# A change to a kernel

A Trainium2 kernel in raw Bass. Each change is traced through the code before it is run; then its result is given, and at the end why.

## The inputs

From the reference program:

~~~python
D_MODEL = 1024
BATCH = 1
SEQ = 512
DEPTH = 2
MEM_LEN = 256
D_FF = 2816
CONV_CH = 256
CONV_W = 31
SC_CH = 256
SC_W = 3
N_HEADS = 8
HEAD_DIM = 64
ATT_W = N_HEADS * HEAD_DIM
IDX_HEADS = 4
IDX_DIM = 64
TOPK_MAX = 256
Q_BLOCK = 128
ROPE_THETA = 10000.0
XA_HEADS = 4
XA_DIM = D_MODEL // XA_HEADS
MIX_W = CONV_CH + SC_CH + ATT_W
SPLIT_SIZES = (CONV_CH, CONV_CH,
               SC_CH, SC_CH, SC_CH,
               ATT_W, ATT_W, ATT_W,
               IDX_HEADS * IDX_DIM, IDX_DIM, IDX_HEADS)
N_IN = sum(SPLIT_SIZES)
SPLIT_POINTS = tuple(int(v) for v in np.cumsum(SPLIT_SIZES)[:-1])
IDX_SCALE = (IDX_HEADS ** -0.5) * (IDX_DIM ** -0.5)
EPS = 1e-6
MLA_HEADS = 4
MLA_NOPE = 128
MLA_ROPE = 64
MLA_V = 128
MLA_Q_RANK = 384
MLA_KV_RANK = 256
MLA_ROPE_BASE = 10000.0
GLA_HEADS = 4
GLA_DK = 32
GLA_DV = 64
GLA_GATE_RANK = 16
GLA_GATE_NORM = 16.0
GLA_CHUNK = 64
RET_HEADS = 4
RET_DK = 32
RET_DV = 64
RET_CHUNK = 64
RET_ROPE_BASE = 10000.0
D_IN = sum(IN_SIZES)
def setup_inputs(seed=0):
    out = dict(first_inputs(seed))
    for name, value in second_inputs(seed + 1).items():
        if name != "x":
            out[name + "_2"] = value
    return out
def setup_inputs(seed=0):
    import zlib
    import numpy as np
    out = dict(_drawn_inputs(seed))
    spreads = {}
    factors = {'ffn1_norm': 3.982,
     'conf_ln_g': 4.667,
     'conf_ln_b': 3.669,
     'xa_norm': 8.0,
     'mem_norm': 8.0,
     'ffn2_norm': 3.561,
     'final_norm': 3.674,
     'mla_q_norm_2': 6.896,
     'mla_out_norm_2': 9.217,
     'gla_b_gate_2': 8.0,
     'gla_out_norm_2': 21.883,
     'ret_out_norm_2': 33.301,
     'ffn_norm_2': 3.228,
     'ffn_conv_b_2': 4.66,
     'final_norm_2': 21.581}
    for name, (base, spread) in spreads.items():
        noise = np.random.default_rng([zlib.crc32(name.encode()), seed]).standard_normal(out[name].shape)
        drawn = base * np.exp(spread * noise) if base else spread * noise
        out[name] = __import__('jax').numpy.asarray(drawn.astype(out[name].dtype))
    for name, factor in factors.items():
        out[name] = (out[name] * factor).astype(out[name].dtype)
    return out
~~~

## The kernel

This version passes the check below. Parts that the changes do not touch are left out, as marked.

~~~python
import numpy as np
import concourse.bass as bass
from concourse import mybir
F32 = mybir.dt.float32
F32R = mybir.dt.float32r
I32 = mybir.dt.int32
U8 = mybir.dt.uint8
ACT = mybir.ActivationFunctionType
ALU = mybir.AluOpType
AXX = mybir.AxisListType.X
P = 128
S = 512
T = S // P
# ... lines 14 to 43 left out
LEAD = 2
# ... lines 45 to 53 left out
        self.sem, self.per_layer, self.lead = sem, per_layer, lead
# ... lines 55 to 61 left out
def program(nc, x_in, mem_in, pos_in, par1, par2, convpar, consts, masks, gate_w,
# ... lines 63 to 95 left out
    p2 = place("params2", [NPAR2])
# ... lines 97 to 99 left out
    hf = place("scaled", [2, S])
# ... lines 101 to 167 left out
    cq_hi = place("cq_hi", [3, S], F32R)
    cq_lo = place("cq_lo", [3, S], F32R)
    ck_hi = place("ck_hi", [2, S], F32R)
    ck_lo = place("ck_lo", [2, S], F32R)
# ... lines 172 to 199 left out
    vgr = place("vgr", [T, S])
    pair_at = top[0]
    pair = place("pair", [len(BLOCKS), MH, P])
    cq = place("c_q", [3, S], at=pair_at)
    ckv = place("c_kv", [2, S], at=pair_at + 3 * S * 4)
# ... lines 205 to 224 left out
    bank = [banks[:, i, :] for i in range(8)]
# ... lines 226 to 241 left out
    class NormSems:
# ... lines 243 to 248 left out
        scaled = sig("norm_scaled", 0)
        hi = sig("norm_hi", 0, LEAD)
        lo = sig("norm_lo", 0, LEAD)
    class Norm:
        def __init__(self, k, norms, tiles_before, parts_before, per_norms=0, per_tiles=0, tiles=T):
# ... lines 254 to 260 left out
            self.scaled = Signal(NormSems.scaled.sem, per_tiles, tiles_before)
# ... lines 262 to 267 left out
    attnorm, cqnorm, cknorm, ffn3norm = [
        Norm(k, 2 + 4 * L + i, 2 * KD + N1 * L + before, N1 * L + before, 4, N2)
        for i, (k, before) in enumerate([(KD, 0), (3, KD), (2, KD + 3), (KD, KD + 5)])]
# ... lines 271 to 337 left out
    z_ev = sig("z_evicted", 15, LEAD)
    vz_ev = sig("vz_evicted", T)
# ... lines 340 to 364 left out
    QN0, KN0, MO0, GB0, GO0, RO0, FN0 = KD, KD + 3, KD + 5, KD + 9, KD + 10, KD + 12, KD + 14
# ... lines 366 to 418 left out
    def norm_act_squares(act, n, l, src, ready, width=S):
        for k in range(n.k):
            ready(act, k)
            act.wait_ge(n.sum.sem, n.sum(l, max(k - 1, 0)))
            act.activation(sq[:, k % 2, 0:width], src(k), ACT.Square).then_inc(n.sq.sem, 1)
    def norm_act_root(act, n, l):
        act.wait_ge(n.inv.sem, n.inv(l, 2))
        act.activation(st[:, 2, 0:n.tiles], st[:, 1, 0:n.tiles], ACT.Sqrt).then_inc(n.rstd.sem, 1)
    def norm_act_hi(act, n, l, hi_dst, width=S):
        for k in range(n.k):
            act.wait_ge(n.scaled.sem, n.scaled(l, k + 1))
            act.activation(hi_dst(k), hf[:, k % 2, 0:width], ACT.Copy).then_inc(n.hi.sem, 1)
# ... lines 431 to 447 left out
    def norm_dve_inverse(v, n, l):
        v.wait_ge(n.spread.sem, n.spread(l, 1))
        v.tensor_scalar(st[:, 0, 0:n.tiles], bank[6][:, 0:n.tiles], 1.0 / (n.k * P), 1e-6, ALU.mult, ALU.add)\
            .then_inc(n.inv.sem, 1)
        v.wait_ge(n.inv.sem, n.inv(l, 1))
        v.reciprocal(st[:, 1, 0:n.tiles], st[:, 0, 0:n.tiles]).then_inc(n.inv.sem, 1)
# ... lines 454 to 460 left out
    def norm_dve_diagonals(v, n, l):
        v.wait_ge(n.rstd.sem, n.rstd(l, 1))
        refine_root(v, st[:, 2, 0:n.tiles], st[:, 0, 0:n.tiles], st[:, 1, 0:n.tiles], n.inv.sem, n.inv(l, 2))
        for t in range(n.tiles):
            last = v.tensor_scalar(dg[:, 0, t, :], ident[:, :], st[:, 2, t:t + 1], None, ALU.mult)
        last.then_inc(n.dg.sem, 1)
    def norm_dve_scale(v, n, l, src, gain, hi_dst, lo_dst, plain_dst=None, width=S):
        v.wait_ge(n.spread.sem, n.spread(l, 2))
        def lo(k):
            v.wait_ge(n.hi.sem, n.hi(l, k + 1))
            v.tensor_tensor(lo_dst(k), hf[:, k % 2, 0:width], f32(hi_dst(k)), ALU.subtract).then_inc(n.lo.sem, 1)
        for k in range(n.k):
            if plain_dst is None:
                v.wait_ge(n.lo.sem, n.lo(l, max(k - 1, 0)))
            out = hf[:, k % 2, 0:width] if plain_dst is None else plain_dst(k)
            if gain is None:
                v.tensor_tensor(out, src(k), bank[7][:, 0:width], ALU.mult).then_inc(n.scaled.sem, 1)
            else:
                v.scalar_tensor_tensor(out, src(k), gain(k), bank[7][:, 0:width], ALU.mult, ALU.mult)\
                    .then_inc(n.scaled.sem, 1)
            if plain_dst is None and k >= 1:
                lo(k - 1)
        if plain_dst is None:
            lo(n.k - 1)
    def norm_pe_totals(pe, n, l):
        pe.wait_ge(n.sum.sem, n.sum(l, n.k))
        for t in range(n.tiles):
            mm = pe.matmul(bank[6][:, t:t + 1], ssum[:, t * P:(t + 1) * P], ones[:, 0:1], start=True, stop=True)
        mm.then_inc(n.spread.sem, 1)
    def norm_pe_spread(pe, n, l):
        pe.wait_ge(n.dg.sem, n.dg(l, 1))
        for t in range(n.tiles):
            mm = pe.matmul(bank[7][:, t * P:(t + 1) * P], ones[:, :], dg[:, 0, t, :], start=True, stop=True)
        mm.then_inc(n.spread.sem, 1)
    def norm_act(act, n, l, src, ready, hi_dst=None, width=S):
        norm_act_squares(act, n, l, src, ready, width)
        norm_act_root(act, n, l)
        if hi_dst is not None:
            norm_act_hi(act, n, l, hi_dst, width)
    def norm_dve(v, n, l, src, gain, hi_dst=None, lo_dst=None, plain_dst=None, width=S):
        norm_dve_inverse(v, n, l)
        norm_dve_diagonals(v, n, l)
        norm_dve_scale(v, n, l, src, gain, hi_dst, lo_dst, plain_dst, width)
    def norm_pe(pe, n, l):
        norm_pe_totals(pe, n, l)
        norm_pe_spread(pe, n, l)
# ... lines 507 to 522 left out
    def products_done(eng, ch):
        eng.wait_ge(Ring.done, ch.n + 1 + LEAD)
    def ffn_pe(pe, f, l, at):
        norm_pe(pe, f.norm, l)
# ... lines 527 to 547 left out
    def ffn_act(act, f, l, at, ready, conv):
        norm_act(act, f.norm, l, x_tile, ready, hh_tile)
        with act.Fori(0, KF // 2) as i:
            for s in range(2):
                tile = i * 2 + s
                if conv:
                    products_done(act, at(0, tile))
# ... lines 555 to 559 left out
                else:
                    products_done(act, at(0, tile))
# ... lines 562 to 564 left out
                act.activation(ah[:, bass.ds(tile, 1), :], af[:, s, :], ACT.Copy).then_inc(f.act_hi.sem, 1)
    def ffn_dve(v, f, l, at, gain, conv, half, next_norm, next_l):
        norm_dve(v, f.norm, l, x_tile, gain, hh_tile, hl_tile)
        with v.Fori(0, KF // 2) as i:
            for s in range(2):
# ... lines 570 to 576 left out
                products_done(v, at(1, tile))
# ... lines 578 to 583 left out
        def add(d):
            products_done(v, at(2 * KF + 1, d))
# ... lines 586 to 607 left out
    def attention_act(act, a, l, scale, unmasked_banks, key_tiles, t_hi, emit_y):
        for s in range(a.items + AHEAD + LAG + 2):
# ... lines 610 to 618 left out
            if AHEAD <= s < a.items + AHEAD:
# ... lines 620 to 624 left out
                act.activation(t_hi[h % 2][:, 0:n, t * P:(t + 1) * P],
                               bank[2 + i % 2][:, 0:n * P].rearrange("p (n q) -> p n q", n=n), ACT.Copy)\
# ... lines 627 to 637 left out
                v.wait_ge(a.score.sem, a.score(l, s + 1))
                gate(v, 2 + s % 4)
                if bias_of is None:
                    v.tensor_reduce(small[:, s % 4, 0:1], scores, AXX, ALU.max).then_inc(a.max.sem, 1)
                else:
                    v.tensor_tensor_reduce(probs[:, s % 4, 0:n], scores, bias_of(s % T), 1.0, TAKEN,
                                           ALU.add, ALU.max, small[:, s % 4, 0:1]).then_inc(a.max.sem, 1)
                v.wait_ge(a.max.sem, a.max(l, s + 1))
                v.tensor_scalar(small[:, s % 4, 1:2], small[:, s % 4, 0:1], -scale, None, ALU.mult)\
                    .then_inc(a.neg.sem, 1)
            if 1 <= s <= a.items:
                i = s - 1
                n = key_tiles(i % T) * P
                v.wait_ge(a.exp.sem, a.exp(l, i + 1))
                v.reciprocal(small[:, i % 4, 3:4], small[:, i % 4, 2:3]).then_inc(a.inv.sem, 1)
                v.wait_ge(a.inv.sem, a.inv(l, i + 1))
                v.tensor_scalar(probs[:, i % 4, 0:n], probs[:, i % 4, 0:n], small[:, i % 4, 3:4], None, ALU.mult)\
                    .then_inc(a.prob.sem, 1)
            if AHEAD + 1 <= s <= a.items + AHEAD:
                i = s - AHEAD - 1
                h, t = i // T, i % T
                n = key_tiles(t)
                v.wait_ge(a.pt_hi.sem, a.pt_hi(l, i + 1))
                v.tensor_tensor(t_lo[h % 2][:, 0:n, t * P:(t + 1) * P],
                                bank[2 + i % 2][:, 0:n * P].rearrange("p (n q) -> p n q", n=n),
                                f32(t_hi[h % 2][:, 0:n, t * P:(t + 1) * P]), ALU.subtract).then_inc(a.pt_lo.sem, 1)
            if emit_y is not None and s >= T + AHEAD + LAG + 2 and (s - AHEAD - LAG - 2) % T == 0:
                emit_y((s - AHEAD - LAG - 2) // T - 1)
    def causal_tiles(t):
        return t + 1
    def at1(l):
        return lambda c, i=0: Chunk(0, C1, l, c, i)
    def mid_chunk(l, m):
# ... lines 671 to 677 stand in the diff
    def head_rows(h):
        return slice(64 * (h % 2), 64 * (h % 2) + 64)
    def dsa_bias(t):
        return bias[:, BIAS_AT[t]:BIAS_AT[t] + (t + 1) * P]
    def kv_bank(i):
        return bank[2 + i % 2] if i < 8 else bank[(4, 5, 2, 3)[i - 8]]
    def kv_parts(i):
        if i < 8:
            return km_hi[:, i, :], km_lo[:, i, :], M
        half, mt = (i - 8) // 2, (i - 8) % 2
        return vm_hi[:, mt, half * S:(half + 1) * S], vm_lo[:, mt, half * S:(half + 1) * S], S
    def kv_chunk(l, i):
        return mid_chunk(l, MEMK_CHUNK + i if i < 8 else MEMV_CHUNK + 4 * ((i - 8) // 2) + 3)
    def mix1_pe(pe, l):
        norm_pe(pe, mixnorm, l)
        def tile(j, ready=None):
            ch = mid_chunk(l, tile_chunk(j))
            landed(pe, ch)
            pe.wait_ge(evicted.sem, evicted(l, j - 1))
            column_tile(pe, ch, bank[j % 2][:, :], KD, hh_tile, hl_tile).then_inc(Ring.done, 1)
        ch = at1(l)(60)
        landed(pe, ch)
        for k in range(KD):
            pe.wait_ge(mixnorm.lo.sem, mixnorm.lo(l, k + 1))
            mm = mm3(pe, bank[4][0:IDXH, :], wh[:, ch.slot, 4 * k:4 * k + 4], wl[:, ch.slot, 4 * k:4 * k + 4],
                     hh[:, k, :], hl[:, k, :], k == 0, k == KD - 1)
        mm.then_inc(Ring.done, 1)
        for j in range(2):
            tile(j)
        pe.wait_ge(widx_row_s.sem, widx_row_s(l, 1))
        for t in range(T):
            mm = pe.matmul(bank[5][:, 4 * t:4 * t + 4], widx_row[0:IDXH, t * P:(t + 1) * P], ident[0:IDXH, 0:IDXH],
                           start=True, stop=True)
        mm.then_inc(widx_ps.sem, 1)
        for j in range(2, SHORT_TILE):
            tile(j)
            if j == LN_MEAN:
# ... lines 715 to 718 left out
            if j == LN_VAR:
# ... lines 720 to 769 left out
    def xat_pe(pe, l):
# ... lines 771 to 779 left out
        norm_pe_totals(pe, xanorm, l)
        for i in range(4, 8):
            mem_key(i)
        norm_pe_spread(pe, xanorm, l)
# ... lines 784 to 824 left out
    def mix1_act(act, l):
        norm_act(act, mixnorm, l, x_tile, lambda a, k: a.wait_ge(ffn1.x.sem, ffn1.x(l, k + 1)), hh_tile)
        products_done(act, at1(l)(60))
        act.activation(widx_row[0:IDXH, :], bank[4][0:IDXH, :], ACT.Copy, scale=IDX_SCALE).then_inc(widx_row_s.sem, 1)
        def evict(j):
            products_done(act, mid_chunk(l, tile_chunk(j)))
            rotary = j - IDX_TILE if IDX_TILE <= j < SHORT_TILE else None
            if rotary is None:
                n = j if j < IDX_TILE else j - SHORT_TILE + 4
                dst = (aval, asig, cgate, bh, bgate)[n // 2][:, n % 2, :]
            elif rotary < 3:
                dst = ix_raw[:, rotary, :]
            else:
                dst = qk_raw[:, rotary - 3, :]
            func = ACT.Sigmoid if j in (2, 3) else ACT.Copy
            act.activation(dst, bank[j % 2][:, :], func).then_inc(evicted.sem, 1)
            if rotary is not None:
                act.wait_ge(evicted.sem, evicted(l, j + 1))
                swapped = ix_swap[:, rotary, :] if rotary < 3 else qk_swap[:, rotary - 3, :]
                swap_halves(act, swapped, dst, 32, swap1[rotary].sem)
        for j in range(3):
            evict(j)
        act.wait_ge(widx_ps.sem, widx_ps(l, 1))
        act.activation(widx_tok[:, :], bank[5][:, 0:16], ACT.Copy).then_inc(widx_tok_s.sem, 1)
        for j in range(3, SHORT_TILE):
            evict(j)
            if j == LN_MEAN + 1:
# ... lines 852 to 866 left out
        products_done(act, mid_chunk(l, V_CHUNK + 3))
        for t in range(T):
            act.activation(v_hi[:, t, :], bank[4 + t][:, :], ACT.Copy).then_inc(v_hi_s.sem, 1)
        act.wait_ge(score.sem, score(l, 12))
        for j in range(SHORT_TILE, 21):
            evict(j)
        act.wait_ge(ya.sem, ya(l, 2))
        for k in range(2):
            act.activation(hh[:, k, :], acc[:, k, :], ACT.Copy).then_inc(yab_hi.sem, 1)
        for k in range(2):
            act.wait_ge(yb_s.sem, yb_s(l, k + 1))
            act.activation(hh[:, 2 + k, :], yb[:, k, :], ACT.Copy).then_inc(yab_hi.sem, 1)
        act.wait_ge(yab_lo.sem, yab_lo(l, 4))
        def out_hi(h):
            r = head_rows(h)
            act.activation(hh[r, 4 + h // 2, :], bank[4 + h % 2][r, :], ACT.Copy).then_inc(dsa.y_hi.sem, 1)
        attention_act(act, dsa, l, 64 ** -0.5, None, causal_tiles, pt_hi, out_hi)
    def xat_act(act, l):
        for k in range(KD):
            act.wait_ge(mscaled.sem, mscaled(l, k + 1))
            act.activation(mh_hi[:, k, :], mf[:, k % 2, :], ACT.Copy).then_inc(mhi.sem, 1)
        norm_act_squares(act, xanorm, l, x_tile, lambda a, k: a.wait_ge(out1_x.sem, out1_x(l, k + 1)))
        def kv(i):
            hi, _, n = kv_parts(i)
            products_done(act, kv_chunk(l, i))
            act.activation(hi, kv_bank(i)[:, 0:n], ACT.Copy).then_inc(kv_hi.sem, 1)
        for i in range(4):
            kv(i)
        norm_act_root(act, xanorm, l)
        for i in range(4, 8):
            kv(i)
        norm_act_hi(act, xanorm, l, hh_tile)
        for i in range(8, 12):
            kv(i)
        for d in range(KD):
            products_done(act, mid_chunk(l, XQ_CHUNK + d))
            act.activation(qx_hi[:, d, :], bank[d % 2][:, :], ACT.Copy).then_inc(qx_hi_s.sem, 1)
        def out_hi(h):
            for e in range(2):
                act.activation(hh[:, 2 * h + e, :], bank[4 + 2 * (h % 2) + e][:, :], ACT.Copy)\
# ... lines 907 to 909 left out
        v.tensor_tensor(tmp[:, 0, :], raw_tile, cos, ALU.mult).then_inc(sem, 1)
        ready()
        v.tensor_tensor(tmp[:, 1, :], swapped, sin, ALU.mult).then_inc(sem, 1)
        v.wait_ge(sem, n + 2)
        v.tensor_tensor(tmp[:, 2, :], tmp[:, 0, :], tmp[:, 1, :], ALU.add).then_inc(sem, 1)
        v.wait_ge(sem, n + 3)
        v.tensor_scalar(hi, tmp[:, 2, :], 1.0, None, ALU.mult).then_inc(sem, 1)
        v.wait_ge(sem, n + 4)
        return v.tensor_tensor(lo, tmp[:, 2, :], f32(hi), ALU.subtract)
    def mix1_dve(v, l):
        norm_dve(v, mixnorm, l, x_tile, lambda k: par1_at(1, k), hh_tile, hl_tile)
        v.wait_ge(tab_sin, 2)
        def rope(j):
            hi = ix_hi[:, j, :] if j < 3 else qk_hi[:, j - 3, :]
            lo = ix_lo[:, j, :] if j < 3 else qk_lo[:, j - 3, :]
            raw_tile = ix_raw[:, j, :] if j < 3 else qk_raw[:, j - 3, :]
            swapped = ix_swap[:, j, :] if j < 3 else qk_swap[:, j - 3, :]
            v.wait_ge(evicted.sem, evicted(l, IDX_TILE + j + 1))
            rotate(v, raw_tile, swapped, cos1[:, :], sin1[:, :], rt, hi, lo, rope1.sem,
                   rope1(l, 5 * j), lambda: v.wait_ge(swap1[j].sem, swap1[j](l, 64))).then_inc(rope1.sem, 1)
        v.memset(xpad[:, :, 0:CONVW - 1], 0.0).then_inc(glu.sem, 1)
        v.wait_ge(evicted.sem, evicted(l, 4))
        for k in range(2):
            v.tensor_tensor(xpad[:, k, CONVW - 1:], aval[:, k, :], asig[:, k, :], ALU.mult).then_inc(glu.sem, 1)
        v.wait_ge(glu.sem, glu(l, 3))
        for j in range(CONVW):
            for k in range(2):
                w = p1[:, CW0 + 2 * j + k:CW0 + 2 * j + k + 1]
                if j == 0:
                    v.tensor_scalar(acc[:, k, :], xpad[:, k, 0:S], w, p1[:, CB0 + k:CB0 + k + 1], ALU.mult, ALU.add)\
                        .then_inc(conv1.sem, 1)
                else:
# ... lines 942 to 962 stand in the diff
            n = (t + 1) * P
            w = widx_tok[:, 4 * t + h:4 * t + h + 1]
            v.wait_ge(relu.sem, relu(l, i + 1))
            if h == 0:
                v.tensor_scalar(dsa_bias(t), rbuf[:, i % 2, 0:n], w, None, ALU.mult).then_inc(score.sem, 1)
            else:
                v.wait_ge(score.sem, score(l, i))
                v.scalar_tensor_tensor(dsa_bias(t), rbuf[:, i % 2, 0:n], w, dsa_bias(t), ALU.mult, ALU.add)\
                    .then_inc(score.sem, 1)
        v.wait_ge(score.sem, score(l, 12))
        for t in range(1, T):
            diag = bias[:, BIAS_AT[t] + t * P:BIAS_AT[t] + (t + 1) * P]
            v.tensor_tensor(diag, diag, causal[:, 3 * P:S], ALU.add).then_inc(cut.sem, 1)
        v.wait_ge(cut.sem, cut(l, 3))
        gate(v, 1)
        with v.Fori(0, ROUNDS) as r:
            v.wait_ge(topk.sem, topk(l, r * 6))
            gate(v, 0)
            for t in range(1, T):
                v.max(best[:, 8 * (t - 1):8 * t], dsa_bias(t)).then_inc(topk.sem, 1)
            v.wait_ge(topk.sem, topk(l, r * 6 + 3))
            gate(v, 0)
            for t in range(1, T):
                v.match_replace(dsa_bias(t), best[:, 8 * (t - 1):8 * t], dsa_bias(t), TAKEN).then_inc(topk.sem, 1)
        v.tensor_scalar(dsa_bias(0), causal[:, 3 * P:S], 1.0, None, ALU.mult).then_inc(bias_s.sem, 1)
        v.wait_ge(topk.sem, topk(l, 3 * 2 * ROUNDS))
# ... lines 989 to 996 stand in the diff
                .then_inc(v_lo_s.sem, 1)
        v.wait_ge(evicted.sem, evicted(l, 21))
        for k in range(2):
            v.tensor_tensor(cgate[:, k, :], cgate[:, k, :], bh[:, k, :], ALU.mult).then_inc(scin.sem, 1)
        v.wait_ge(scin.sem, scin(l, 2))
        for lag in range(3):
            for k in range(2):
                w = p1[:, SC0 + 2 * (2 - lag) + k:SC0 + 2 * (2 - lag) + k + 1]
                if lag == 0:
                    v.tensor_scalar(yb[:, k, :], cgate[:, k, :], w, None, ALU.mult).then_inc(scconv.sem, 1)
                else:
                    v.wait_ge(scconv.sem, scconv(l, 2 * lag + k - 1))
                    v.scalar_tensor_tensor(yb[:, k, lag:S], cgate[:, k, 0:S - lag], w, yb[:, k, lag:S],
                                           ALU.mult, ALU.add).then_inc(scconv.sem, 1)
        v.wait_ge(scconv.sem, scconv(l, 6))
        for k in range(2):
            v.tensor_tensor(yb[:, k, :], yb[:, k, :], bgate[:, k, :], ALU.mult).then_inc(yb_s.sem, 1)
        for k in range(4):
            v.wait_ge(yab_hi.sem, yab_hi(l, k + 1))
            v.wait_ge(yb_s.sem, yb_s(l, 2))
            v.tensor_tensor(hl[:, k, :], acc[:, k, :] if k < 2 else yb[:, k - 2, :], f32(hh[:, k, :]), ALU.subtract)\
                .then_inc(yab_lo.sem, 1)
        v.wait_ge(bias_s.sem, bias_s(l, 4))
        v.wait_ge(yab_lo.sem, yab_lo(l, 4))
        def out_lo(h):
            r = head_rows(h)
            v.wait_ge(dsa.y_hi.sem, dsa.y_hi(l, h + 1))
            v.tensor_tensor(hl[r, 4 + h // 2, :], bank[4 + h % 2][r, :], f32(hh[r, 4 + h // 2, :]), ALU.subtract)\
                .then_inc(dsa.y_lo.sem, 1)
        attention_dve(v, dsa, l, 64 ** -0.5, SCORE_BANKS, dsa_bias, causal_tiles, pt_hi, pt_lo, out_lo)
    def xat_dve(v, l):
        def mem_lo(k):
# ... lines 1029 to 1036 left out
        def add_mix(d):
            products_done(v, mid_chunk(l, OUT_CHUNK + d))
# ... lines 1039 to 1046 left out
        norm_dve_inverse(v, xanorm, l)
        norm_dve_diagonals(v, xanorm, l)
        for i in range(4, 8):
            kv(i)
        norm_dve_scale(v, xanorm, l, x_tile, lambda k: par1_at(2, k), hh_tile, hl_tile)
# ... lines 1052 to 1063 left out
        def add_cross(d):
            products_done(v, mid_chunk(l, XO_CHUNK + d))
            v.tensor_tensor(x[:, d, :], x[:, d, :], bank[d % 2][:, :], ALU.add).then_inc(wo_x.sem, 1)
        add_tiles(v, add_cross, ffn2norm, l)
    def mix2_chunk(l, m):
        return Chunk(L * C1, C2, l, m)
    def z_chunk(j):
        return j if j < 11 else j + 4
    VZ_CHUNK, U_CHUNK, OUT2_CHUNK = 11, 19, 24
# ... lines 1073 to 1075 left out
    def u_chunk(l, i):
        return mix2_chunk(l, U_CHUNK + (0, 0, 1, 1, 2, 2, 3, 3, 3, 3, 4, 4, 4, 4)[i])
# ... lines 1078 to 1080 left out
        if i < 6:
            return qr_hi[:, i - 4, :], qr_lo[:, i - 4, :]
        if i < 10:
            return kn_hi[:, i - 6, :], kn_lo[:, i - 6, :]
        return vm2_hi[:, i - 10, :], vm2_lo[:, i - 10, :]
    def key_rows(h):
        return slice(DK * h, DK * (h + 1))
    def pair_rows(a, h):
        return pair[:, FIRST_BLOCK[a]:FIRST_BLOCK[a] + T - a, h, :]
    def score_banks(n):
        return banks[:, 4 * (n % 2):4 * (n % 2) + MH, 0:P]
    def mix2_pe(pe, l):
        norm_pe(pe, attnorm, l)
        def tile(j):
            ch = mix2_chunk(l, z_chunk(j))
            landed(pe, ch)
            pe.wait_ge(z_ev.sem, z_ev(l, j - 1))
            column_tile(pe, ch, bank[j % 2][:, :], KD, hh_tile, hl_tile,
                        ready=lambda k: pe.wait_ge(attnorm.lo.sem, attnorm.lo(l, k + 1))).then_inc(Ring.done, 1)
        for j in range(6):
            tile(j)
        pe.wait_ge(tables2_in.sem, tables2_in(l, 16 * 8))
        pe.wait_ge(z_ev.sem, z_ev(l, 1))
        pe.matmul(bank[7][:, :], gw[0:16, :], glr[0:16, :], start=True, stop=True).then_inc(gk_ps.sem, 1)
        for j in range(6, 11):
            tile(j)
        for c in range(4):
            ch = mix2_chunk(l, VZ_CHUNK + c)
            landed(pe, ch)
            for kk in range(2):
                for t in range(T):
                    rows = slice(t * P, (t + 1) * P)
                    mm = mm3(pe, bank[2 + t][:, :], hh[:, 2 * c + kk, rows], hl[:, 2 * c + kk, rows],
# ... lines 1114 to 1124 stand in the diff
                mm = pe.matmul(score_banks(n)[:, h, :], k_tile(r), q_tile(r), start=True, stop=True)
            return mm
        def values(v0, done, out_sig):
            for h in range(MH):
                for a in range(T):
                    mm = pe.matmul(bank[4 + h][:, a * P:S], vgr[:, a, v0 + h // 2 * P:v0 + (h // 2 + 1) * P],
                                   pair_rows(a, h), start=(a == 0), stop=(a == T - 1))
                mm.then_inc(out_sig.sem, 1)
        pe.wait_ge(vz_ev.sem, vz_ev(l, T))
        pe.wait_ge(z_ev.sem, z_ev(l, 15))
        pe.wait_ge(cknorm.scaled.sem, cknorm.scaled(l, 2))
        pe.wait_ge(rrope.sem, rrope(l, 6))
        for b, (a, c) in enumerate(BLOCKS):
            pe.wait_ge(ret_at.sem, ret_at(l, b - 1))
            key_query(b, lambda r: rqk[r, 1, a * P:(a + 1) * P], lambda r: rqk[r, 0, c * P:(c + 1) * P])\
                .then_inc(ret_ps.sem, 1)
        pe.wait_ge(ret_at.sem, ret_at(l, len(BLOCKS)))
        values(2 * P, ret_at, ret_out)
        pe.wait_ge(ret_y.sem, ret_y(l, MH))
        for lv in range(LEVELS):
            pe.wait_ge(lev_q.sem, lev_q(l, 2 * (lv + 1)))
            for a in range(T):
                n = lv * T + a
                pe.wait_ge(lev_at.sem, lev_at(l, n - 1))
                rows = slice(a * P, (a + 1) * P)
                key_query(n, lambda r: ke[r, lv % 2, rows], lambda r: qe[r, lv % 2, rows])\
                    .then_inc(lev_ps.sem, 1)
        pe.wait_ge(lev_at.sem, lev_at(l, LEVELS * T))
        pe.wait_ge(lev_q.sem, lev_q(l, 18))
        pe.wait_ge(k3_s.sem, k3_s(l, 3))
        for n, (a, c) in enumerate(FAR):
            pe.wait_ge(far_at.sem, far_at(l, n - 1))
            key = (lambda r: ke[r, 0, a * P:(a + 1) * P]) if c == a + 1 else (lambda r: k3[r, (0, 1, 2)[n - 3], :])
# ... lines 1158 to 1160 left out
        pe.wait_ge(cqnorm.lo.sem, cqnorm.lo(l, 3))
        for c in range(3):
            ch = mix2_chunk(l, U_CHUNK + c)
# ... lines 1164 to 1166 left out
            for e in range(2):
                mm = column_tile(pe, ch, bank[U_BANK[2 * c + e]][:, :], 3, lambda k: cq_hi[:, k, :],
                                 lambda k: cq_lo[:, k, :], first=3 * e)
            mm.then_inc(Ring.done, 1)
        pe.wait_ge(cknorm.lo.sem, cknorm.lo(l, 2))
        pe.wait_ge(gla_y.sem, gla_y(l, MH))
        ch = mix2_chunk(l, U_CHUNK + 3)
        landed(pe, ch)
        for e in range(4):
            mm = column_tile(pe, ch, bank[4 + e][:, :], 2, lambda k: ck_hi[:, k, :], lambda k: ck_lo[:, k, :],
                             first=2 * e)
        mm.then_inc(Ring.done, 1)
        ch = mix2_chunk(l, U_CHUNK + 4)
        landed(pe, ch)
        pe.wait_ge(u_lo.sem, u_lo(l, 6))
        for t in range(T):
            rows = slice(t * P, (t + 1) * P)
            for k in range(2):
                mm = mm3(pe, bank[U_BANK[10 + t]][:, :], ck_hi[:, k, rows], ck_lo[:, k, rows],
# ... lines 1186 to 1213 left out
        pe.wait_ge(mla.pt_lo.sem, mla.pt_lo(l, mla.items))
        for k in range(KD):
            pe.wait_ge(hs_dg.sem, hs_dg(l, k + 1))
            pe.wait_ge(hs_n.sem, hs_n(l, k - 1))
            for t in range(T):
                out = bank[2 + k % 2][:, t * P:(t + 1) * P]
                if k < 4:
                    mm = pe.matmul(out, ones[:, :], dg[:, k % 2, t, :], start=True, stop=True)
                else:
                    pe.matmul(out, halves[:, 0, :], dg[:, k % 2, 2 * t, :], start=True, stop=False)
                    mm = pe.matmul(out, halves[:, 1, :], dg[:, k % 2, 2 * t + 1, :], start=False, stop=True)
            mm.then_inc(hs_bc.sem, 1)
        for d in range(KD):
            ch = mix2_chunk(l, OUT2_CHUNK + d)
            landed(pe, ch)
            pe.wait_ge(out2_x.sem, out2_x(l, d - 1))
            column_tile(pe, ch, bank[d % 2][:, :], KD, hh_tile, hl_tile,
                        ready=lambda k: pe.wait_ge(hs_lo.sem, hs_lo(l, k + 1))).then_inc(Ring.done, 1)
    def mix2_act(act, l):
        norm_act(act, attnorm, l, x_tile, lambda a, k: a.wait_ge(ffn3.x.sem, ffn3.x(l, k + 1 - KD)), hh_tile)
        def evict(j):
            products_done(act, mix2_chunk(l, z_chunk(j)))
            dst = (glr[:, :], gqk[:, 0, :], gqk[:, 1, :], rqk[:, 0, :], rqk[:, 1, :], kr_raw[:, :], cq[:, 0, :],
                   cq[:, 1, :], cq[:, 2, :], ckv[:, 0, :], ckv[:, 1, :], gates[:, 0, :], gates[:, 1, :],
                   gates[:, 2, :], gates[:, 3, :])[j]
            act.activation(dst, bank[j % 2][:, :], ACT.Silu if j >= 11 else ACT.Copy).then_inc(z_ev.sem, 1)
        for j in range(6):
            evict(j)
            if j == 4:
                act.wait_ge(z_ev.sem, z_ev(l, 5))
                swap_halves(act, rswap, rqk, DK // 2, rswap_s.sem)
            if j == 5:
                act.wait_ge(z_ev.sem, z_ev(l, 6))
# ... lines 1247 to 1265 stand in the diff
                src = diff[:, n % 2, :]
            else:
                act.wait_ge(lev_d.sem, lev_d(l, 15))
                src = diff[:, 1, :] if n == 7 else cum[:, :]
            if n >= 2:
                act.wait_ge(lev_q.sem, lev_q(l, 2 * (min(n, 7) - 1)))
            act.activation(edec[:, n % 2, :], src, ACT.Exp, scale=1.0 / 16).then_inc(lev_e.sem, 1)
        def branch_out(h, tile, done, evicted_sig):
            r = head_rows(h)
            act.wait_ge(done.sem, done(l, h + 1))
            act.activation(yf[r, tile + h // 2, :], bank[4 + h][r, :], ACT.Copy).then_inc(evicted_sig.sem, 1)
        decay_exp(0)
        decay_exp(1)
        for h in range(MH):
            branch_out(h, 6, ret_out, ret_y)
        for n in range(2, 9):
            decay_exp(n)
        act.activation(etot[:, :], cum[:, P - 1:S:P], ACT.Exp, scale=1.0 / 16).then_inc(etot_s.sem, 1)
        for n, (a, c) in enumerate(FAR):
            act.wait_ge(far_ps.sem, far_ps(l, n + 1))
            act.activation(pair[:, FIRST_BLOCK[a] + c - a, :, :],
                           score_banks(n), ACT.Copy).then_inc(far_at.sem, 1)
        for h in range(MH):
            branch_out(h, 4, gla_out, gla_y)
        for i in range(14):
            products_done(act, u_chunk(l, i))
            dst = qr_raw[:, i - 4, :] if i in (4, 5) else u_parts(i)[0]
            act.activation(dst, bank[U_BANK[i]][:, :], ACT.Copy).then_inc(u_hi.sem, 1)
            if i in (4, 5):
                act.wait_ge(u_hi.sem, u_hi(l, i + 1))
                swap_halves(act, qr_swap[:, i - 4, :], qr_raw[:, i - 4, :], 32, qrswap_s[i - 4].sem)
        def out_plain(h):
            act.activation(yf[:, h, :], bank[4 + h % 2][:, :], ACT.Copy).then_inc(mla.y_hi.sem, 1)
# ... lines 1299 to 1304 left out
            act.activation(sq[:, k % 2, :], yf[:, k, :], ACT.Square).then_inc(hs_sq.sem, 1)
        act.wait_ge(hs_inv.sem, hs_inv(l, 1))
        act.activation(st[:, 2, :], st[:, 1, :], ACT.Sqrt).then_inc(hs_rstd.sem, 1)
        for k in range(KD):
            if k < 4:
                act.wait_ge(hs_n.sem, hs_n(l, k + 1))
            else:
                act.wait_ge(hs_g.sem, hs_g(l, k - 3))
            act.activation(hh[:, k, :], hf[:, k % 2, :], ACT.Copy).then_inc(hs_hi.sem, 1)
    def mix2_dve(v, l):
        norm_dve(v, attnorm, l, x_tile, lambda k: p2[:, k:k + 1], hh_tile, hl_tile)
        v.wait_ge(tables2_in.sem, tables2_in(l, 16 * 8))
        v.wait_ge(gk_ps.sem, gk_ps(l, 1))
        v.tensor_scalar(zb[:, 0, :], bank[7][:, :], p2[:, GB0:GB0 + 1], None, ALU.add).then_inc(gk_dve.sem, 1)
        v.wait_ge(gk_dve.sem, gk_dve(l, 1))
        v.scalar_tensor_tensor(zb[:, 1, :], zb[:, 0, :], -1.0, zb[:, 0, :], ALU.mult, ALU.min)\
            .then_inc(gk_dve.sem, 1)
        v.wait_ge(rswap_s.sem, rswap_s(l, 16 * 8))
        for e in range(2):
            v.wait_ge(z_ev.sem, z_ev(l, 5))
            if e == 1:
                v.wait_ge(rrope.sem, rrope(l, 3))
            v.tensor_tensor(rt[:, 0, :], rqk[:, e, :], rcos[:, :], ALU.mult).then_inc(rrope.sem, 1)
            v.tensor_tensor(rt[:, 1, :], rswap[:, e, :], rsin[:, :], ALU.mult).then_inc(rrope.sem, 1)
            v.wait_ge(rrope.sem, rrope(l, 3 * e + 2))
            v.tensor_tensor(rqk[:, e, :], rt[:, 0, :], rt[:, 1, :], ALU.add).then_inc(rrope.sem, 1)
        v.wait_ge(z_ev.sem, z_ev(l, 6))
        v.wait_ge(rrope.sem, rrope(l, 6))
        rotate(v, kr_raw[:, :], kr_swap[:, :], mcos[:, :], msin[:, :], rt, kr_hi[:, :], kr_lo[:, :], krrope.sem,
               krrope(l, 0), lambda: v.wait_ge(krswap_s.sem, krswap_s(l, 64))).then_inc(krrope.sem, 1)
        v.wait_ge(gk_act.sem, gk_act(l, 2))
        v.scalar_tensor_tensor(zb[:, 0, :], zb[:, 0, :], 0.0, zb[:, 1, :], ALU.min, ALU.subtract)\
            .then_inc(gk_dve.sem, 1)
# ... lines 1338 to 1348 stand in the diff
                .then_inc(ret_at.sem, 1)
        def level(lv):
            if lv < 7:
                size = P >> lv
                blocks = cum[:, :].rearrange("p (n b) -> p n b", b=size)
                middle = blocks[:, :, size // 2 - 1:size // 2].to_broadcast([P, S // size, size])
                v.wait_ge(gk_dve.sem, gk_dve(l, 4))
                v.tensor_tensor(diff[:, lv % 2, :].rearrange("p (n b) -> p n b", b=size), blocks, middle,
                                ALU.subtract).then_inc(lev_d.sem, 1)
                v.wait_ge(lev_d.sem, lev_d(l, 2 * lv + 1))
                v.scalar_tensor_tensor(diff[:, lv % 2, :], diff[:, lv % 2, :], -1.0, diff[:, lv % 2, :],
                                       ALU.mult, ALU.min).then_inc(lev_d.sem, 1)
        def level_qk(lv):
            if lv < 7:
                v.wait_ge(lev_e.sem, lev_e(l, lv + 1))
                v.scalar_tensor_tensor(qe[:, lv % 2, :], gqk[:, 0, :], QK, edec[:, lv % 2, :], ALU.mult, ALU.mult)\
                    .then_inc(lev_q.sem, 1)
                v.tensor_tensor(ke[:, lv % 2, :], gqk[:, 1, :], edec[:, lv % 2, :], ALU.mult).then_inc(lev_q.sem, 1)
            else:
                v.tensor_scalar(qe[:, 1, :], gqk[:, 0, :], QK, None, ALU.mult).then_inc(lev_q.sem, 1)
                v.tensor_scalar(ke[:, 1, :], gqk[:, 1, :], 1.0, None, ALU.mult).then_inc(lev_q.sem, 1)
        level(0)
        level(1)
        level_qk(0)
        level_qk(1)
        v.wait_ge(ret_out.sem, ret_out(l, MH))
        for a in range(T):
            last = v.memset(pair[:, FIRST_BLOCK[a], :, :], 0.0)
        last.then_inc(zero_at.sem, 1)
        v.wait_ge(zero_at.sem, zero_at(l, 1))
        for lv in range(LEVELS):
            if lv + 2 < 7:
                level(lv + 2)
# ... lines 1382 to 1433 left out
        for k in range(KD):
            if k + 1 < KD:
                diagonals(k + 1)
            gain = p2[:, out_gain(k):out_gain(k) + 1]
# ... lines 1438 to 1447 left out
        def add_mix(d):
            products_done(v, mix2_chunk(l, OUT2_CHUNK + d))
# ... lines 1450 to 1458 left out
    with nc.Block() as block:
        @block.sync
        def _(sp):
# ... lines 1462 to 1475 left out
            with sp.Fori(0, L) as l:
                sp.wait_ge(finalnorm.scaled.sem, finalnorm.scaled(0, KD))
                sp.wait_ge(ffn3.x.sem, ffn3.x(l, 0))
                sp.dma_start(p2[:, :], par2[l, :, :]).then_inc(par2_in.sem, 16)
# ... lines 1480 to 1488 left out
            for k in range(KD):
                sp.wait_ge(endnorm.scaled.sem, endnorm.scaled(0, k + 1))
# ... lines 1491 to 1504 left out
        def _(act):
            act.wait_ge(led, len(leads))
            act.wait_ge(x_in_sem, 32)
            norm_act(act, memnorm, 0, lambda k: memn[:, k, :], lambda a, k: None, width=M)
# ... lines 1509 to 1517 left out
            norm_act(act, finalnorm, 0, x_tile, lambda a, k: a.wait_ge(ffn2.x.sem, ffn2.x(L - 1, k + 1)))
            act.wait_ge(finalnorm.scaled.sem, finalnorm.scaled(0, KD))
# ... lines 1520 to 1523 left out
            norm_act(act, endnorm, 0, x_tile, lambda a, k: a.wait_ge(ffn3.x.sem, ffn3.x(L - 1, k + 1)))
        @block.vector
        def _(v):
# ... lines 1527 to 1531 left out
            norm_dve(v, memnorm, 0, lambda k: memn[:, k, :], None, plain_dst=lambda k: memn[:, k, :], width=M)
# ... lines 1533 to 1560 left out
            norm_dve(v, finalnorm, 0, x_tile, lambda k: p1[:, FIN1 + k:FIN1 + k + 1], plain_dst=x_tile)
            v.wait_ge(finalnorm.scaled.sem, finalnorm.scaled(0, KD))
            norm_dve_sum(v, attnorm, 0)
            with v.Fori(0, L) as l:
# ... lines 1565 to 1567 left out
                ffn_dve(v, ffn3, l, ffn3_at(l), lambda k: p2[:, FN0 + k:FN0 + k + 1], True, 1.0, attnorm, l + 1)
            norm_dve(v, endnorm, 0, x_tile, lambda k: p2[:, FIN2 + k:FIN2 + k + 1], plain_dst=x_tile)
        @block.tensor
        def _(pe):
# ... lines 1572 to 1574 left out
            norm_pe(pe, memnorm, 0)
# ... lines 1576 to 1580 left out
            norm_pe(pe, finalnorm, 0)
# ... lines 1582 to 1584 left out
            norm_pe(pe, endnorm, 0)
# ... lines 1586 to 1624 left out
def layouts(inputs):
# ... lines 1626 to 1658 left out
    for l in range(L):
# ... lines 1660 to 1663 left out
        nope, rope = uq[:, :, :128].reshape(384, 512), uq[:, :, 128:].reshape(384, 256)
        ukv = a["mla_w_ukv_2"][l].reshape(256, MH, 256)
        uk, uv = ukv[:, :, :128].reshape(256, 512), ukv[:, :, 128:].reshape(256, 512)
        uq = col_chunks(np.concatenate([nope, rope], axis=1)).reshape(3, 2, P, 3 * P).transpose(0, 2, 1, 3)
# ... lines 1668 to 1700 left out
~~~

## The check

Each version is built for the chip and then run in the instruction-level simulator with its race detector on. The run must end, and the outputs must be finite and agree with the reference within bounds. A version can fail by a data race, a semaphore race, a deadlock, NaN or inf, wrong values, a read of memory that it has not written, or a refusal by the build. The simulator fills memory that was never written with NaN and refuses most reads of bytes that still belong to an earlier tile. The race detector takes semaphore waits and drains, with what follows from them, as order. Queue order serves between TensorE's matmuls and transposes, except in the row-tile case below; on another engine it does not order a compute instruction's write after an earlier compute instruction's read, whatever the distance. It also counts as data races, when nothing orders them, two engines on one PSUM bank and 32-partition quadrant, reads included; two matmuls from different row tiles of one tiling mode into one bank and quadrant; and two Pool instructions in which different Q7 cores both read or both write the same 16 partitions, the cores being counted from each operand's start partition. A wait on an engine's compute instruction covers its earlier compute instructions. Most reads of SBUF or PSUM bytes last written under another tensor's name are refused, padding included.

## Change 1, to the kernel above

~~~diff
--- before.py
+++ after.py
@@ -671,7 +671,7 @@
         return Chunk(0, C1, l, 61 + m)
     def tile_chunk(j):
         return j if j < 15 else j + 4
-    LN_MEAN, LN_VAR = 11, 13
+    LN_MEAN, LN_VAR = 12, 14
     CONV_TILE, IDX_TILE, SHORT_TILE = 0, 4, 15
     V_CHUNK, OUT_CHUNK, MEMK_CHUNK, MEMV_CHUNK, XQ_CHUNK, XO_CHUNK = 15, 25, 33, 41, 49, 57
     IDX_SCALE = IDXH ** -0.5 * 64 ** -0.5
@@ -942,21 +942,27 @@
                     v.wait_ge(conv1.sem, conv1(l, 2 * j + k - 1))
                     v.scalar_tensor_tensor(acc[:, k, :], xpad[:, k, j:j + S], w, acc[:, k, :], ALU.mult, ALU.add)\
                         .then_inc(conv1.sem, 1)
-        for j in range(7):
+        for j in range(3):
             rope(j)
         v.wait_ge(ln_mean.sem, ln_mean(l, 1))
         v.wait_ge(conv1.sem, conv1(l, 2 * CONVW))
         for k in range(2):
             v.scalar_tensor_tensor(acc[:, k, :], bank[2][:, :], -1.0 / 256, acc[:, k, :], ALU.mult, ALU.add)\
                 .then_inc(ln_dev.sem, 1)
+        for j in range(3, 7):
+            rope(j)
         v.wait_ge(ln_var.sem, ln_var(l, 1))
         v.tensor_scalar(asig[:, 0, :], bank[3][:, :], 1.0 / 256, 1e-5, ALU.mult, ALU.add).then_inc(ln_inv.sem, 1)
         v.wait_ge(ln_inv.sem, ln_inv(l, 1))
         v.reciprocal(asig[:, 1, :], asig[:, 0, :]).then_inc(ln_inv.sem, 1)
+        for j in range(7, 9):
+            rope(j)
         v.wait_ge(ln_rstd.sem, ln_rstd(l, 1))
         refine_root(v, aval[:, 0, :], asig[:, 0, :], asig[:, 1, :], ln_inv.sem, ln_inv(l, 2))
         for k in range(2):
             v.tensor_tensor(acc[:, k, :], acc[:, k, :], aval[:, 0, :], ALU.mult).then_inc(ln_y.sem, 1)
+        for j in range(9, 11):
+            rope(j)
         v.wait_ge(widx_tok_s.sem, widx_tok_s(l, 1))
         for i in range(12):
             t, h = 1 + i // IDXH, i % IDXH
@@ -989,8 +995,6 @@
         for t in range(1, T):
             v.tensor_scalar(dsa_bias(t), dsa_bias(t), TAKEN_BELOW, MASKED, ALU.is_gt, ALU.mult)\
                 .then_inc(bias_s.sem, 1)
-        for j in range(7, 11):
-            rope(j)
         for t in range(T):
             v.wait_ge(v_hi_s.sem, v_hi_s(l, t + 1))
             v.tensor_tensor(v_lo[:, t, :], bank[4 + t][:, :], f32(v_hi[:, t, :]), ALU.subtract)\
@@ -1114,11 +1118,16 @@
                              wh[:, ch.slot, kk * S:(kk + 1) * S], wl[:, ch.slot, kk * S:(kk + 1) * S],
                              c == 0 and kk == 0, c == 3 and kk == 1)
             mm.then_inc(Ring.done, 1)
-        for j in range(11, 15):
-            tile(j)
+        norm_pe_totals(pe, cqnorm, l)
+        tile(11)
         pe.wait_ge(gk_dve.sem, gk_dve(l, 1))
-        norm_pe(pe, cqnorm, l)
-        norm_pe(pe, cknorm, l)
+        norm_pe_spread(pe, cqnorm, l)
+        tile(12)
+        norm_pe_totals(pe, cknorm, l)
+        tile(13)
+        pe.wait_ge(cqnorm.scaled.sem, cqnorm.scaled(l, 3))
+        norm_pe_spread(pe, cknorm, l)
+        tile(14)
         def key_query(n, k_tile, q_tile):
             for h in range(MH):
                 r = key_rows(h)
@@ -1247,19 +1256,23 @@
                 swap_halves(act, kr_swap, kr_raw, 32, krswap_s.sem)
         for j in range(6, 11):
             evict(j)
-        products_done(act, mix2_chunk(l, VZ_CHUNK + 3))
-        for t in range(T):
-            act.activation(vgr[:, t, :], bank[2 + t][:, :], ACT.Copy).then_inc(vz_ev.sem, 1)
         act.wait_ge(gk_dve.sem, gk_dve(l, 2))
         act.activation(zb[:, 1, :], zb[:, 1, :], ACT.Exp).then_inc(gk_act.sem, 1)
         act.wait_ge(gk_act.sem, gk_act(l, 1))
         act.activation(zb[:, 1, :], zb[:, 1, :], ACT.Ln, bias=one[:, 0:1]).then_inc(gk_act.sem, 1)
-        for j in range(11, 15):
-            evict(j)
-        norm_act(act, cqnorm, l, lambda k: cq[:, k, :], lambda a, k: a.wait_ge(z_ev.sem, z_ev(l, 7 + k)),
-                 lambda k: cq_hi[:, k, :])
-        norm_act(act, cknorm, l, lambda k: ckv[:, k, :], lambda a, k: a.wait_ge(z_ev.sem, z_ev(l, 10 + k)),
-                 lambda k: ck_hi[:, k, :])
+        norm_act_squares(act, cqnorm, l, lambda k: cq[:, k, :], lambda a, k: a.wait_ge(z_ev.sem, z_ev(l, 7 + k)))
+        products_done(act, mix2_chunk(l, VZ_CHUNK + 3))
+        for t in range(T):
+            act.activation(vgr[:, t, :], bank[2 + t][:, :], ACT.Copy).then_inc(vz_ev.sem, 1)
+        norm_act_root(act, cqnorm, l)
+        norm_act_squares(act, cknorm, l, lambda k: ckv[:, k, :], lambda a, k: a.wait_ge(z_ev.sem, z_ev(l, 10 + k)))
+        evict(11)
+        norm_act_hi(act, cqnorm, l, lambda k: cq_hi[:, k, :])
+        evict(12)
+        norm_act_root(act, cknorm, l)
+        evict(13)
+        norm_act_hi(act, cknorm, l, lambda k: ck_hi[:, k, :])
+        evict(14)
         def decay_exp(n):
             if n < 7:
                 act.wait_ge(lev_d.sem, lev_d(l, 2 * n + 2))
@@ -1338,11 +1351,15 @@
         v.wait_ge(gk_dve.sem, gk_dve(l, 3))
         v.tensor_tensor_scan(cum[:, :], scanmask[:, :], zb[:, 0, :], 0.0, ALU.mult, ALU.add).then_inc(gk_dve.sem, 1)
         norm_dve_sum(v, cqnorm, l)
-        norm_dve(v, cqnorm, l, lambda k: cq[:, k, :], lambda k: p2[:, QN0 + k:QN0 + k + 1],
-                 lambda k: cq_hi[:, k, :], lambda k: cq_lo[:, k, :])
+        norm_dve_inverse(v, cqnorm, l)
+        norm_dve_diagonals(v, cqnorm, l)
         norm_dve_sum(v, cknorm, l)
-        norm_dve(v, cknorm, l, lambda k: ckv[:, k, :], lambda k: p2[:, KN0 + k:KN0 + k + 1],
-                 lambda k: ck_hi[:, k, :], lambda k: ck_lo[:, k, :])
+        norm_dve_scale(v, cqnorm, l, lambda k: cq[:, k, :], lambda k: p2[:, QN0 + k:QN0 + k + 1],
+                       lambda k: cq_hi[:, k, :], lambda k: cq_lo[:, k, :])
+        norm_dve_inverse(v, cknorm, l)
+        norm_dve_diagonals(v, cknorm, l)
+        norm_dve_scale(v, cknorm, l, lambda k: ckv[:, k, :], lambda k: p2[:, KN0 + k:KN0 + k + 1],
+                       lambda k: ck_hi[:, k, :], lambda k: ck_lo[:, k, :])
         for b, (a, c) in enumerate(BLOCKS):
             v.wait_ge(ret_ps.sem, ret_ps(l, b + 1))
             v.tensor_tensor(pair[:, b, :, :], score_banks(b), decay[:, c - a, :, :], ALU.mult)\
~~~

### Trace

1. The hunks, in order.
- Hunk 1: `LN_MEAN, LN_VAR` go from 11, 13 to 12, 14.
- Hunk 2, `mix1_dve`: the eleven `rope` calls are spread as 0-2, 3-6, 7-8, 9-10 around the layer norm. They use `rt`, `rope1`, `qk_hi`, `qk_lo`; the layer norm reads banks 2 and 3, `asig`, `aval`, `acc`.
- Hunk 3: ropes 7-10 leave their place after `bias_s`.
- Hunk 4, `mix2_pe`: `norm_pe` of `cqnorm` and `cknorm` is split and mixed with tiles 11-14 (banks 6, 7, 0, 1).
- Hunk 5, `mix2_act`: Exp/Ln and the cq squares come before the `vgr` evictions; roots, hi copies and evictions 11-14 alternate.
- Hunk 6, `mix2_dve`: the cknorm sum moves between the cq diagonals and the cq scale.

2. Hunk 1 on PE. The loop `for j in range(2, SHORT_TILE)` has j = 2..14, so `j == LN_MEAN` (12) and `j == LN_VAR` (14) are both met. On ACT, `for j in range(3, SHORT_TILE)` with `if j == LN_MEAN + 1` gives 13, also met. Could ACT hold an `LN_VAR + 1` test, which would now be 15 and outside the range? Those lines (852-866) are left out, so nothing can be concluded from them; a little risk stays.

3. Does the layer norm still progress? DVE ropes 0, 1, 2 wait for `evicted(l, IDX_TILE + j + 1)` = 5, 6, 7. `ln_mean` comes after PE tile 12, which waits for `evicted(l, 11)`, tiles 0-10. ACT reaches those without any DVE wait of the norm. After `evict(13)` ACT enters its `LN_MEAN + 1` block; DVE's `ln_dev` needs only ropes 0-2, conv1 and `ln_mean`. PE tile 14 waits for `evicted(l, 13)`, tiles 0-12, so no cycle shows.

4. The later ropes. Ropes 3-6 need evicted 8..11. Ropes 7 and 8 need 12 and 13, tiles up to 12, and DVE has by then passed `ln_var`, issued after tile 14. Ropes 9 and 10 need 14 and 15, tiles 13 and 14, which precede the score work. The swap DMAs are issued inside the same `evict`. Each wait points to earlier work.

5. Is `rt` reused safely inside the new sequence? Rope j's add waits n+2, the hi copy n+3, the lo subtraction n+4. Rope j+1 writes `tmp[:, 0, :]` and `tmp[:, 1, :]` after the n+3 wait covered the add that read them. It writes `tmp[:, 2, :]` after a wait of 5(j+1)+2, which covers rope j's fifth increment. The order of increments on `rope1` is still j = 0..10, so the numbers keep their meaning, 55 in all. Whether `qk_hi[4:8]` shares bytes with a buffer live during top-k depends on left-out placements.

6. `acc`, `asig` and `aval` across the inserted ropes: no rope names them. `acc` is next written at `ln_y`, after `refine_root`; that follows `ln_var` and `ln_rstd`. The reciprocal still waits `ln_inv(l, 1)`.

7. PE, hunk 4, first part. `norm_pe_totals(pe, cqnorm, l)` writes `bank[6][:, 0:4]` before the `gk_dve` wait. Could DVE still use the bank? Its gk read is of `bank[7]`. Bank 6's last reader was the attnorm inverse, complete before the attnorm `dg` that PE waited for. The VZ products fill banks 2-5, which ACT evicts; bank 6 is apart. `norm_pe_spread(cqnorm)` writes bank 7 after `gk_dve(l, 1)`, so the gk read is closed too.

8. Bank 7 for the second spread. `pe.wait_ge(cqnorm.scaled.sem, cqnorm.scaled(l, 3))` is placed before it. All three DVE reads of bank 7 in the cq scale are complete then. Bank 6 in the ck totals: PE has waited cq's `dg`, after DVE's inverse read. Both banks are ordered.

9. Shared norm semaphores. The `Norm` counts are cumulative, cq before ck.
- `spread` increments: totals cq, spread cq, totals ck, spread ck.
- `sum`: cq three, then ck two. `inv`: all cq's (inverse and refinement), then ck's.
- `rstd`, `dg`, `scaled`, `hi` and `lo` likewise. Apart from the leads, only one engine increments each. No wait for a norm's own increment can be met by the other norm's increment.

10. `ssum`. DVE's ck sum overwrites it before the cq scale. `norm_dve_inverse(cqnorm)` first waited `spread(l, 1)`, which means the PE totals have read `ssum`. `sq`: ACT's ck square 0 waits `cknorm.sum(l, 0)`, numerically all cq sums, so the slot 0 used for cq k=2 is free.

11. `st` and `dg`. The ck inverse writes `st[:, 0]`, and DVE queue order would not order that after its own reads. The cq scale began with `v.wait_ge(n.spread.sem, n.spread(l, 2))`; PE's spread waited `dg(l, 1)`, so all diagonal and refinement reads are done. ACT's cq root is covered by `rstd`. The ck diagonals overwrite `dg` after the same spread wait. `hf`: ck k=0 waits `lo(l, 0)`, all cq lows, each of which waited its hi copy.

12. Deadlock run for mix2.
- ACT evicts 6-10, waits `gk_dve` 2 (DVE needs only gk_ps), does Exp/Ln, then the cq squares while DVE sums.
- PE finishes VZ before its totals wait for `sum` 3, so ACT's `VZ_CHUNK + 3` is met; then ACT takes root cq after DVE's inverse and squares ck.
- PE tile 11 needs `z_ev(l, 10)`; ACT `evict(11)` follows. PE spread cq needs `dg`, after the root. Tile 12 needs z_ev 11, already met by evictions 0-10. Totals ck need the two ck sums, issued by DVE before its scale.
- Tile 13 needs z_ev 12, `evict(11)`. PE then waits scaled 3; DVE scale is fed by ACT's hi cq, which precedes `evict(12)`.
- ACT root ck follows `evict(12)`, whose tile is done; it feeds `dg`, then the spread. `evict(13)` has its tile before the spread. Tile 14 needs z_ev 13. ACT's hi ck needs only the spread, and `evict(14)` comes last. The chain ends.

13. Exit to retention. PE still waits `vz_ev(l, T)`, `z_ev(l, 15)` and `cknorm.scaled(l, 2)` before `key_query` writes banks 0-7. These cover the vgr reads of 2-5, evictions from 0 and 1, and bank 7. `cq`/`ckv` lie under `pair`; the first `pair` write waits `ret_ps`, after that scaled wait, and the ck squares precede it through the sums.

14. Early `cq_hi` writes while tiles 12-14 read `hh`/`hl`: `cq_hi` has its own `place` without `at=`, and no printed line puts it over `hh`. The placing lines between are left out.

15. Forecast. The riskiest new access is the ck spread into bank 7, closed by the `cqnorm.scaled(l, 3)` wait; the ck sum into `ssum` is closed by `spread(l, 1)`. No fault follows from the printed lines. What remains is the unseen ACT part of the layer norm and the placements. The version should pass.

Verdict before the run: it passes the check (chance of passing: 80 in 100).

### Result

The version passed the check.

## Why change 1 passed

A near version deadlocked:

~~~text
DeadlockException: Deadlock detected!
simulate(): machine quiescent with 25 timeline(s) still parked — deadlock:
  Core 0: DVE waits for ACT, ACT waits for DVE.
  The program has branches, so an instruction said to be still to come may never run.
  Core 0: DVE is stuck at I-5530 (TensorScalarPtr, kernel.py:1349): gk_act (Sem204) is 0 and must be >= 2. ACT I-2381 (Activation, kernel.py:1261) would add 1, but comes 3 instructions after I-2375, where ACT is stuck; 1 more instruction would add to i
~~~

From that version to this one:

~~~diff
--- before.py
+++ after.py
@@ -1257,9 +1257,9 @@
         for j in range(6, 11):
             evict(j)
-        norm_act_squares(act, cqnorm, l, lambda k: cq[:, k, :], lambda a, k: a.wait_ge(z_ev.sem, z_ev(l, 7 + k)))
         act.wait_ge(gk_dve.sem, gk_dve(l, 2))
         act.activation(zb[:, 1, :], zb[:, 1, :], ACT.Exp).then_inc(gk_act.sem, 1)
         act.wait_ge(gk_act.sem, gk_act(l, 1))
         act.activation(zb[:, 1, :], zb[:, 1, :], ACT.Ln, bias=one[:, 0:1]).then_inc(gk_act.sem, 1)
+        norm_act_squares(act, cqnorm, l, lambda k: cq[:, k, :], lambda a, k: a.wait_ge(z_ev.sem, z_ev(l, 7 + k)))
         products_done(act, mix2_chunk(l, VZ_CHUNK + 3))
         for t in range(T):
~~~

The riskiest move puts `norm_act_squares(act, cqnorm, ...)` ahead of work that used to come before it. For k = 2 that helper waits for `n.sum(l, 1)`, the first cq sum. DVE issues `norm_dve_sum(v, cqnorm, l)` only after `v.wait_ge(gk_act.sem, gk_act(l, 2))`, and both `gk_act` increments are ACT's own Exp and Ln.

Here ACT first waits for `gk_dve(l, 2)`, which DVE reaches before its `gk_act` wait. ACT then runs Exp and Ln, and only then the squares. DVE gets its two increments, scans and sums, and the third square proceeds.

The near version had the squares before the Exp and Ln. Squares 0 and 1 need no cq sum; the third does. The message shows DVE waiting for `gk_act` >= 2 at value 0, with the ACT Activation that would add 1 still ahead of the place where ACT is stuck. ACT's stuck instruction is likely that third square; the message does not name its semaphore. The deciding rule comes from the code: each engine runs its own stream in order, so a wait must not stand before the increment that its answer depends on.

The other new risks close too: `ssum` is rewritten after `n.spread(l, 1)`, and bank 7 after `cqnorm.scaled(l, 3)`.

On a chip. No chip run of this version is shown, and a pass in the simulator leaves that open.

The trace in hindsight. The forecast was right. Step 12 decides it by running ACT as "does Exp/Ln, then the cq squares while DVE sums", but it never names the `gk_act(l, 2)` wait in front of the DVE sums, and step 15 ranks other places as riskiest.

False in step 12: "DVE needs only gk_ps"; DVE also waits for `tables2_in` and its own `gk_dve(l, 1)`. Also in step 12: "ACT's hi ck needs only the spread"; `norm_act_hi` waits for `n.scaled(l, k + 1)`, so the DVE scale must run too.

The wait values recounted in steps 3, 4, 5 and 12 hold. Steps 2, 5 and 14 rested on left-out lines; the pass settles their doubts for the simulator: the `LN_VAR` part of ACT, and the placements of `qk_hi`, `qk_lo` and `cq_hi`.

To carry over. When squares that wait on another engine's sums are moved earlier on a queue, check what that engine waits for before its first sum, and that the increments it needs stand ahead of the moved block. Count from which loop trip the block first waits: here two trips are free and the third is not.
